# A change to a kernel

A Trainium2 kernel in Tile for eight cores. Each change is traced through the code before it is run; then its result is given, and at the end why.

## The inputs

From the reference program:

~~~python
D_MODEL = 1024
BATCH = 1
SEQ = 1024
DEPTH = 2
CTX_LEN = 256
GRID_W = 64
N_MIXERS = 3
MIXER_POOL = 0
MIXER_ATTN = 1
MIXER_RET = 2
POOL_WINDOWS = (2, 4, 8, 16)
POOL_GROUP = D_MODEL // 4
ATTN_HEADS = 8
ATTN_KV_HEADS = 2
ATTN_HEAD_DIM = D_MODEL // ATTN_HEADS
ATTN_GROUP = ATTN_HEADS // ATTN_KV_HEADS
Q_BLOCK = 128
ROPE_THETA = 10000.0
RET_HEADS = 4
RET_DK = D_MODEL // RET_HEADS
RET_DV = 2 * D_MODEL // RET_HEADS
RET_CHUNK = 128
D_FF = 2816
CONV_WIDTH = 3
EPS = 1e-6
kernel_name = 'hybrid_pool_gqa_retention_convffn_dit'
_drawn_inputs = setup_float32
def setup_float32(seed: int = 0) -> dict:
    key = jax.random.key(0)
    ks = jax.random.split(key, 22)
    n_pool, n_attn, n_ret = _layer_counts()
    d = D_MODEL
    def nrm(k, shape):
        return jax.random.normal(k, shape, jnp.float32)
    def w(k, shape, fan_in, gain=1.0):
        return nrm(k, shape) * (gain * fan_in ** -0.5)
    def ones_noise(k, shape):
        return 1.0 + 0.05 * nrm(k, shape)
    decay_base = jnp.asarray(np.log(2.0 ** (5 + np.arange(RET_HEADS)) - 1.0).astype(np.float32))
    return {
        'x': nrm(ks[0], (BATCH, SEQ, d)),
        'c': nrm(ks[1], (BATCH, d)),
        'ctx': nrm(ks[2], (BATCH, CTX_LEN, d)),
        'c_ctx': nrm(ks[3], (d,)),
        'ada_w': w(ks[4], (DEPTH, d, 6 * d), d, 0.5),
        'ada_b': 0.01 * nrm(ks[5], (DEPTH, 6 * d)),
        'norm_w': ones_noise(ks[6], (DEPTH, 2, d)),
        'pool_w': w(ks[7], (n_pool, 4, POOL_GROUP, POOL_GROUP), POOL_GROUP),
        'pool_b': 0.01 * nrm(ks[8], (n_pool, d)),
        'pool_scale': ones_noise(ks[9], (n_pool, d)),
        'attn_w_qkv': w(ks[10], (n_attn, d, (ATTN_HEADS + 2 * ATTN_KV_HEADS) * ATTN_HEAD_DIM), d),
        'attn_q_gain': ones_noise(ks[11], (n_attn, ATTN_HEAD_DIM)),
        'attn_k_gain': ones_noise(ks[12], (n_attn, ATTN_HEAD_DIM)),
        'attn_w_o': w(ks[13], (n_attn, ATTN_HEADS * ATTN_HEAD_DIM, d), ATTN_HEADS * ATTN_HEAD_DIM),
        'ret_w_in': w(ks[14], (n_ret, d, 2 * RET_HEADS * RET_DK + 2 * RET_HEADS * RET_DV), d),
        'ret_decay_logit': decay_base[None, None, :] + 0.1 * nrm(ks[15], (n_ret, 2, RET_HEADS)),
        'ret_gn_w': ones_noise(ks[16], (n_ret, RET_HEADS * RET_DV)),
        'ret_w_out': w(ks[17], (n_ret, RET_HEADS * RET_DV, d), RET_HEADS * RET_DV),
        'ffn_w_up': w(ks[18], (DEPTH, d, 2 * D_FF), d),
        'ffn_conv_w': w(ks[19], (DEPTH, CONV_WIDTH, 2 * D_FF), CONV_WIDTH),
        'ffn_conv_b': 0.01 * nrm(ks[20], (DEPTH, 2 * D_FF)),
        'ffn_w_down': w(ks[21], (DEPTH, D_FF, d), D_FF),
    }
def setup_float32(seed=0):
    import zlib
    import numpy as np
    out = dict(_drawn_inputs(seed))
    spreads = {}
    factors = {'ctx': 8.0,
     'c_ctx': 3.441,
     'ada_b': 3.839,
     'pool_b': 8.0,
     'pool_scale': 3.914,
     'attn_q_gain': 8.0,
     'attn_k_gain': 8.0,
     'ffn_conv_b': 8.0}
    for name, (base, spread) in spreads.items():
        noise = np.random.default_rng([zlib.crc32(name.encode()), seed]).standard_normal(out[name].shape)
        drawn = base * np.exp(spread * noise) if base else spread * noise
        out[name] = __import__('jax').numpy.asarray(drawn.astype(out[name].dtype))
    for name, factor in factors.items():
        out[name] = (out[name] * factor).astype(out[name].dtype)
    return out
def setup_inputs():
    return {k: jnp.asarray(v).astype(jnp.bfloat16) for k, v in setup_float32(0).items()}
~~~

## The kernel

This version passes the check below. Parts that the changes do not touch are left out, as marked.

~~~python
import numpy as np
import ml_dtypes
import concourse.bass as bass
from concourse import mybir
P = 128
D = 1024
KT = 8
R = 8
G8 = [list(range(8))]
FF = 2816
FS = FF // 8
MT = [(0, 128), (128, 128), (256, 96)]
EPS = 1e-6
WINS = (2, 4, 8, 16)
ACT = mybir.ActivationFunctionType
ALU = mybir.AluOpType
AX = mybir.AxisListType
BF = mybir.dt.bfloat16
F32 = mybir.dt.float32
def input_shard_spec():
    return {}
def _pool_tables():
    def block(s, starts, rows, t0s, n):
        out = np.zeros((R, P, 5, n), np.float32)
        for r in range(R):
            for i in range(n):
                t = t0s[r] + i
                for w, win in enumerate(WINS):
                    lo, hi = max(t - win // 2, 0), min(t + win // 2, s)
                    for u in range(lo, hi):
                        assert 0 <= u - starts[r] < rows
                        out[r, u - starts[r], w, i] += 1.0 / (hi - lo)
                    out[r, t - starts[r], w, i] -= 1.0
                out[r, t - starts[r], 4, i] = 1.0
        return out.reshape(R, P, 5 * n)
    a = block(1024, [56 * r for r in range(R)], 128, [64 * r for r in range(R)], 64)
    b = block(1024, [504 + 56 * r for r in range(R)], 128, [512 + 64 * r for r in range(R)], 64)
    c = block(256, [24 * r for r in range(R)], 88, [32 * r for r in range(R)], 32)
    t = np.concatenate([a, b, c], axis=2)
    return t.reshape(R * P, -1).astype(ml_dtypes.bfloat16)
def _rope_tables():
    inv = 10000.0 ** (-np.arange(0, 64, 2, dtype=np.float32) / 64.0)
    out = np.zeros((R, P, 2, 2, 2, 32), np.float32)
    for r in range(R):
        for p in range(P):
            t = (p // 64) * 512 + 64 * r + p % 64
            for axis, pos in enumerate((t // 64, t % 64)):
                ang = np.float32(pos) * inv
                out[r, p, 0, axis, :, :] = np.cos(ang)[None]
                out[r, p, 1, axis, 0, :] = -np.sin(ang)
                out[r, p, 1, axis, 1, :] = np.sin(ang)
    return out.reshape(R * P, 256)
def kernel(tc, ins, outs):
# ... lines 54 to 59 left out
    pid_act = nc.scalar.partition_id()
    from contextlib import ExitStack, contextmanager
    nb = [0]
    with ExitStack() as es:
        cst = es.enter_context(tc.sbuf_pool(name="cst", bufs=1))
        wp = es.enter_context(tc.sbuf_pool(name="wp", bufs=1))
        wk = es.enter_context(tc.sbuf_pool(name="wk", bufs=1))
        ps = es.enter_context(tc.psum_pool(name="ps", bufs=1))
        pre_es = es.enter_context(ExitStack())
# ... lines 69 to 71 left out
        def strict(*engines):
            traced = nc.cur_bb.bb.instructions
            start = len(traced)
            yield
            traced = nc.cur_bb.bb.instructions
            prev = {}
            for k, i in enumerate(traced):
                if i.engine in engines:
                    if k >= start and i.engine in prev:
                        tc.add_manual_dep(i, prev[i.engine].name, mybir.DependencyInfo(mybir.DependencyClass.NoSync, mybir.DependencyReason.DATA), reason="program order")
                    prev[i.engine] = i
        PE_, DV_, AC_ = mybir.EngineType.PE, mybir.EngineType.DVE, mybir.EngineType.Activation
        ring = {"banks": list(range(8)), "i": 0}
        def set_ring(banks):
            ring["banks"], ring["i"] = banks, 0
        def bank(shape, dt=F32, at=None):
            if at is None:
                at = ring["banks"][ring["i"] % len(ring["banks"])]
                ring["i"] += 1
            nb[0] += 1
            return ps.tile(shape, dt, name=f"bk{nb[0]}", offset=2048 * at)
        sp, ac = nc.sync, nc.scalar
        def after(later, earlier):
            tc.add_manual_dep(later.ins, earlier.ins.name, mybir.DependencyInfo(mybir.DependencyClass.Sync, mybir.DependencyReason.DATA), reason="load order")
        rows_c = pre.tile([16, P], BF, name="rows_c")
        sp.dma_start(out=rows_c[0:8, :], in_=ins["c"][0].rearrange("(k p) -> k p", p=P))
        ac.dma_start(out=rows_c[8:16, :], in_=ins["c_ctx"].rearrange("(k p) -> k p", p=P))
        ident = cst.tile([P, P], BF, name="ident")
        ac.dma_start(out=ident[:], in_=id_d[:, :])
        wa0 = pre.tile([P, KT, 640], BF, name="wa0")
        for c0, cn in ((0, 384), (384, 256)):
            sp.dma_start(
                out=wa0[:, :, c0 : c0 + cn],
                in_=ins["ada_w"][0][:, bass.ds(pid_sp * 640 + 1024 + c0, cn)].rearrange("(k p) n -> p k n", p=P),
            )
        xsc = pre.tile([P, D], BF, name="xsc")
        ac.dma_start(out=xsc[0:88, :], in_=ctx[0, bass.ds(pid_act * 24, 88), :])
        ptab = pre.tile([P, 800], BF, name="ptab")
        ac.dma_start(out=ptab[:], in_=pt_d[bass.ds(pid_act * P, P), :])
        xs0 = pre.tile([P, D], BF, name="xs0")
        ac.dma_start(out=xs0[:], in_=x[0, bass.ds(pid_act * 56, 128), :])
        rows1 = pre.tile([P, P], BF, name="rows1")
        sp.dma_start(out=rows1[0:96, :], in_=ins["ada_b"].rearrange("l (t p) -> (l t) p", p=P))
        sp.dma_start(out=rows1[96:128, :], in_=ins["norm_w"].rearrange("l j (t p) -> (l j t) p", p=P))
        rows2 = pre.tile([16, P], BF, name="rows2")
        sp.dma_start(out=rows2[0:8, :], in_=ins["pool_b"].rearrange("l (t p) -> (l t) p", p=P))
        sp.dma_start(out=rows2[8:16, :], in_=ins["pool_scale"].rearrange("l (t p) -> (l t) p", p=P))
        xs1 = pre.tile([P, D], BF, name="xs1")
        ac.dma_start(out=xs1[:], in_=x[0, bass.ds(pid_act * 56 + 504, 128), :])
        pw = pre.tile([P, 4, 2, 256], BF, name="pw")
        sp.dma_start(out=pw[:], in_=ins["pool_w"][0].rearrange("g (k p) n -> p g k n", p=P))
        rowsv = pre.tile([16, FS], BF, name="rowsv")
        for av in range(2):
            sp.dma_start(out=rowsv[8 * av : 8 * av + 6, :], in_=ins["ffn_conv_w"].rearrange("l q f -> (l q) f")[:, bass.ds(pid_sp * FS + av * FF, FS)])
            sp.dma_start(out=rowsv[8 * av + 6 : 8 * av + 8, :], in_=ins["ffn_conv_b"][:, bass.ds(pid_sp * FS + av * FF, FS)])
        wup = [wp.tile([P, KT, 2, FS], BF, name="wup0"), None]
        wdn = [wp.tile([P, 3, D], BF, name=f"wdn{l}") for l in range(2)]
        wqkv = wp.tile([P, KT, 1536], BF, tag="wq", name="wqkv")
        wo = wp.tile([P, KT, D], BF, tag="wo", name="wo")
        wa1 = wp.tile([P, KT, 768], BF, tag="wx", name="wa1")
        def load_up(l):
            r = []
            for av in range(2):
                r.append(sp.dma_start(
                    out=wup[l][:, :, av, :],
                    in_=ins["ffn_w_up"][l][:, bass.ds(pid_sp * FS + av * FF, FS)].rearrange("(k p) n -> p k n", p=P),
                ))
            return r
        def load_dn(l):
            return [
                sp.dma_start(
                    out=wdn[l][:, 0:2, :],
                    in_=ins["ffn_w_down"][l][bass.ds(pid_sp * FS, 256), :].rearrange("(i p) n -> p i n", p=P),
                ),
                sp.dma_start(out=wdn[l][0:96, 2, :], in_=ins["ffn_w_down"][l][bass.ds(pid_sp * FS + 256, 96), :]),
            ]
        ones = cst.tile([P, P], BF, name="ones")
        nc.vector.memset(ones[:], 1.0)
        ulat = cst.tile([P, 6, 1026], BF, name="ulat")
        uctx = cst.tile([P, 6, 258], BF, name="uctx")
        cvw = cst.tile([P, 3, 16], F32, name="cvw")
        nc.vector.memset(cvw[:], 0.0)
        ss = cst.tile([P, 3], F32, name="ss")
        nc.vector.memset(ss[:], 1.0)
        mhalf = cst.tile([P, 8], F32, name="mhalf")
        nc.vector.memset(mhalf[:], -0.5)
        rs = cst.tile([P, 3], F32, name="rs")
        I32 = mybir.dt.int32
        ROOT = float(D) ** 0.5
        def rsqrt(y, src, c1, c0, np_, n, tag):
            hv = wk.tile([P, 64], F32, tag="nr_h" + tag, bufs=2, name="hv")
            t = wk.tile([P, 64], F32, tag="nr_t" + tag, bufs=2, name="nt")
            w = wk.tile([P, 64], F32, tag="nr_w" + tag, bufs=2, name="nw")
            h_, t_, w_ = hv[0:np_, 0:n], t[0:np_, 0:n], w[0:np_, 0:n]
            nc.vector.tensor_scalar(h_, src, 0.5 * c1, 0.5 * c0, ALU.mult, ALU.add)
            nc.vector.tensor_scalar(y.bitcast(I32), h_.bitcast(I32), -0.5, float(0x5F3759DF - (1 << 22)), ALU.mult, ALU.add)
            nc.vector.tensor_tensor(t_, y, y, ALU.mult)
            nc.vector.tensor_tensor(t_, t_, h_, ALU.mult)
            nc.vector.scalar_tensor_tensor(w_, t_, 5.0 / 3.0, t_, ALU.subtract, ALU.mult)
            nc.vector.scalar_tensor_tensor(y, w_, 1.25, y, ALU.add, ALU.mult)
        def pw_rsqrt(y, src, c0, np_, n):
            nc.gpsimd.tensor_scalar(src, src, c0, None, ALU.add)
            nc.gpsimd.tensor_tensor(y, src, mhalf[0:np_, 0:n], ALU.pow)
        def gather(dst, src, pat, stream, sizes=None):
            with tc.collective(replica_groups=G8, shared_outs=[dst], sems=1, stream=stream) as cc:
                inc = cc.remote_dma_broadcast_einops(dst, src, remote_sem=cc.sems[0], repeat=pat, sizes=sizes)
                cc.wait_inc(cc.sems[0], inc, acquire=[dst])
        def alltoall(dst, src, pat, stream):
            with tc.collective(replica_groups=G8, shared_outs=[dst], sems=1, stream=stream) as cc:
                inc = cc.remote_dma_broadcast_einops(dst, src, remote_sem=cc.sems[0], rearrange=pat)
                cc.wait_inc(cc.sems[0], inc, acquire=[dst])
        def bc(ap2, n):
            return ap2.unsqueeze(2).to_broadcast([P, 8, n])
        def col(ap, b):
            return ap[:, :, 1 if b == 2 else 0]
        th = pre.tile([16, P], F32, name="th")
        nc.scalar.activation(th[:], rows_c[:], ACT.Tanh, scale=0.5)
        nc.vector.tensor_scalar(th[:], th[:], 0.5, 0.5, ALU.mult, ALU.add)
        sil = pre.tile([16, P], BF, name="sil")
# ... lines 191 to 193 left out
        cT = cst.tile([P, 2, KT], BF, name="cT")
        nc.vector.tensor_copy(cT[:].rearrange("p a b -> p (a b)"), cb[:])
        def ada_mm(wa, nt, nm):
            pa = bank([P, nt, 2])
            for t in range(nt):
                for k in range(KT):
                    nc.tensor.matmul(pa[:, t, :], wa[:, k, t * P : (t + 1) * P], cT[:, :, k], start=(k == 0), stop=(k == KT - 1))
            mine = cst.tile([P, nt, 2], F32, name=nm + "m")
            return mine, nc.vector.tensor_copy(mine[:], pa[:])
        m_0, ev_ada = ada_mm(wa0, 5, "a0")
        e0t = cst.tile([P, R, 5, 2], F32, name="a0e")
# ... lines 205 to 209 left out
        BN = [64, 64, 32]
        hA = [pre.tile([P, 8, n], BF, name=f"hA{b}") for b, n in enumerate(BN)]
        xT = [cst.tile([P, 8, n], F32, name=f"xT{b}") for b, n in enumerate(BN)]
        pps = {}
        def pool1(b, banks):
            xs, kr, n, off = blocks[b]
            scr = pre.tile([P, D], BF, tag="scr", bufs=2, name="scr")
# ... lines 217 to 224 left out
            pts = pre.tile([P, 256], BF, tag="pts", bufs=2, name="pts")
# ... lines 226 to 231 left out
        ORDER = (2, 0, 1)
# ... lines 233 to 240 left out
        v1 = cst.tile([P, P], F32, name="v1")
# ... lines 242 to 244 left out
        v2 = cst.tile([P, 16], F32, name="v2")
# ... lines 246 to 253 left out
        nw15 = cst.tile([P, 4, 8], F32, name="nw15")
        nc.vector.tensor_scalar(nw15[:].rearrange("p a b -> p (a b)"), v1[:, 96:128], 1.5, None, ALU.mult)
        nc.vector.tensor_scalar(nw15[:, 0, :], v1[:, 96:104], ROOT, None, ALU.mult)
        def modA(eng, dst, scv, l, j):
            eng.scalar_tensor_tensor(dst, scv, 1.0, bc(nw15[:, 2 * l + j, :], 2), ALU.add, ALU.mult)
        m0 = cst.tile([P, 40, 2], F32, name="m0")
        A01 = cst.tile([P, 8, 2], F32, name="A01")
        nc.vector.tensor_tensor(m0[:], e0, v1[:, 8:48].unsqueeze(2).to_broadcast([P, 40, 2]), ALU.add)
        modA(nc.vector, A01[:], m0[:, 0:8, :], 0, 0)
        Gs = cst.tile([P, 8, 2], F32, name="Gs")
        Gb = cst.tile([P, 8, 2], F32, name="Gb")
        A02 = cst.tile([P, 8, 2], F32, name="A02")
        B02b = cst.tile([P, 8, 2], BF, name="B02b")
        g02 = cst.tile([P, 8, 2], F32, name="g02")
        nc.gpsimd.tensor_tensor(Gs[:], m0[:, 8:16, :], bc(v2[:, 8:16], 2), ALU.mult)
        nc.gpsimd.tensor_tensor(Gb[:], Gs[:], bc(v2[:, 0:8], 2), ALU.mult)
        def norm_sums(b, sq=None, dts=(0, 8)):
            n = BN[b]
            if sq is None:
                sq = wk.tile([P, 8, 64], BF, tag="sq", bufs=2, name="sq")
            nc.scalar.activation(sq[:, dts[0] : dts[1], 0:n], xT[b][:, dts[0] : dts[1], :], ACT.Square)
            return sq
        def n_xa(b, A):
            xa = wk.tile([P, 8, 64], F32, tag="xa", bufs=2, name="xa")
            nc.gpsimd.tensor_tensor(xa[:, :, 0 : BN[b]], xT[b][:], bc(col(A, b), BN[b]), ALU.mult)
            return xa
        def n_sums(b, A, sq, at=None, pss=None, xa=None):
            n = BN[b]
            if pss is None:
                pss = bank([P, n], at=at)
            for dt in range(8):
                nc.tensor.matmul(pss[:], ones[:], sq[:, dt, 0:n], start=(dt == 0), stop=(dt == 7))
            return pss, xa or n_xa(b, A)
        def n_chain(b, s_):
            n = BN[b]
            rr = wk.tile([P, 64], F32, tag="rr", bufs=2, name="rr")
            rsqrt(rr[:, 0:n], s_[0][:], 1.0 / D, EPS, P, n, "")
            return rr[:, 0:n].unsqueeze(1).to_broadcast([P, 8, n])
        def n_fin(b, s_, rb, h, B=None, eng=None):
            n = BN[b]
            xa = s_[1]
            if B is None:
                return nc.vector.tensor_tensor(h, xa[:, :, 0:n], rb, ALU.mult)
            nc.vector.tensor_tensor(xa[:, :, 0:n], xa[:, :, 0:n], rb, ALU.mult)
            return eng.tensor_tensor(h, xa[:, :, 0:n], bc(col(B, b), n), ALU.add)
        def hbuf(b):
            n = BN[b]
            return wk.tile([P, 8, n], BF, tag=f"h{n}", bufs=2, name="h")
        def exbuf(shape, name):
            return wk.tile(shape, BF, tag="ex", bufs=5, name=name)
        def pool_z(b, at):
            n = BN[b]
            z = bank([P, 8, n], at=at)
            for g in range(4):
                for m in range(2):
                    for k in range(2):
                        nc.tensor.matmul(z[:, 2 * g + m, :], pw[:, g, k, m * P : (m + 1) * P], hA[b][:, 2 * g + k, :], start=(k == 0), stop=(k == 1))
            return z
        def pool_h(b):
            nc.vector.tensor_tensor(hA[b][:], pps[b][:], bc(col(A01, b), BN[b]), ALU.mult)
        def pool_b(b):
            nc.gpsimd.tensor_tensor(xT[b][:], xT[b][:], bc(col(Gb, b), BN[b]), ALU.add)
        def pool_s(b, z):
            n = BN[b]
            tmp = wk.tile([P, 8, 64], F32, tag="tmp", bufs=2, name="tmp")
            nc.vector.tensor_tensor(tmp[:, :, 0:n], z[:], bc(col(Gs, b), n), ALU.mult)
            return tmp
        def pool_x(b, tmp):
            nc.vector.tensor_tensor(xT[b][:], xT[b][:], tmp[:, :, 0 : BN[b]], ALU.add)
        has = {b: exbuf([P, R, 8, BN[b]], "ha") for b in ORDER}
        h2, h0, h1_ = hbuf(2), hbuf(0), hbuf(1)
        def ag(b, h):
            gather(has[b][:], h[:], "R p k f -> S p R k f", f"h{b}")
        with strict(PE_, DV_, AC_):
            pool_h(2)
            z2 = pool_z(2, 0)
# ... lines 330 to 352 left out
        def convcol(l, q, av, i, mp):
            c0 = 8 * av + (3 * l + q if q < 3 else 6 + l)
            return cvw[0:mp, i, c0 : c0 + 1]
        def taps(l, q0, q1):
            return cvw[:].rearrange("p i (a e) -> p i a e", a=2)[:, :, :, q0:q1]
        def up_bias(l, Bb):
            bu = cst.tile([P, 3, 2, 2], F32, name=f"bu{l}")
            bc_ = cst.tile([P, 3, 2, 2], F32, name=f"bc{l}")
            nc.gpsimd.memset(bu[:, 2, :, :], 0.0)
            def mm(n, pb):
                i, av = divmod(n, 2)
                f0, mp = MT[i]
                for k in range(KT):
                    nc.tensor.matmul(pb[0:mp, 0:2], wup[l][:, k, av, f0 : f0 + mp], Bb[:, k, :], start=(k == 0), stop=(k == KT - 1))
            def ev(n, pb):
                i, av = divmod(n, 2)
                mp = MT[i][1]
                nc.vector.tensor_copy(bu[0:mp, i, av, :], pb[0:mp, 0:2])
            def fin():
                nc.vector.tensor_tensor(bc_[:], bu[:], taps(l, 3 * l + 1, 3 * l + 2).to_broadcast([P, 3, 2, 2]), ALU.mult)
                nc.vector.tensor_tensor(bc_[:], bc_[:], taps(l, 6 + l, 7 + l).to_broadcast([P, 3, 2, 2]), ALU.add)
                return bu, bc_
            return mm, ev, fin
        def patch(l, act):
            pr = wk.tile([P, 3, 2, 3], F32, tag="pt_p", bufs=1, name="pt_p")
            uv = ulat[:].rearrange("p (i a) t -> p i a t", a=2)[:, :, :, 511:514]
            pin(nc.vector.tensor_tensor(pr[:], uv, taps(l, 3 * l, 3 * l + 3), ALU.mult))
            r = wk.tile([P, 3, 2], F32, tag="pt_r", bufs=1, name="pt_r")
            pin(nc.vector.tensor_reduce(r[:], pr[:], AX.X, ALU.add))
            pin(nc.vector.tensor_tensor(r[:], r[:], taps(l, 6 + l, 7 + l).squeeze(3), ALU.add))
            yield
            t = wk.tile([P, 3], F32, tag="pt_t", bufs=1, name="pt_t")
            pin(nc.scalar.activation(t[:], r[:, :, 0], ACT.Tanh, scale=0.5))
            yield
            pin(nc.vector.tensor_tensor(r[:, :, 1], r[:, :, 0], r[:, :, 1], ALU.mult))
            pin(nc.vector.scalar_tensor_tensor(act[:, :, 511], t[:], 1.0, r[:, :, 1], ALU.add, ALU.mult))
            yield
        def up(l, b, ha, bu, hook=None, mid={}):
            n = BN[b]
            nt = n * R
            nv = 511 if b == 0 else nt
            ci = 1 if b == 2 else 0
            u, t0 = (uctx, 0) if b == 2 else (ulat, 512 * b)
            act = wk.tile([P, 3, nt], BF, tag=f"act{nt}", bufs=(2 if nt == 512 else 1), name="act")
            nc_ = [None]
            evs = []
            def finish_pair(i, mp, cv):
                tt = wk.tile([P, 512], BF, tag="tt", bufs=2, name="tt")
                nc.scalar.activation(tt[0:mp, 0:nv], cv[0], ACT.Tanh, scale=0.5)
                nc.gpsimd.tensor_tensor(cv[1], cv[0], cv[1], ALU.mult)
                nc.vector.scalar_tensor_tensor(act[0:mp, i, 0:nv], tt[0:mp, 0:nv], 1.0, cv[1], ALU.add, ALU.mult)
            pend = None
            for i, (f0, mp) in enumerate(MT):
                cv = []
                for av in range(2):
                    pu = bank([P, R, n])
                    for k in range(KT):
                        nc.tensor.matmul(pu[0:mp], wup[l][:, k, av, f0 : f0 + mp], ha[:, :, k, :], start=(k == 0), stop=(k == KT - 1))
                    if callable(bu):
                        bu = bu()
                    if (i, av) in mid:
                        mid[(i, av)]()
                    pf = pu[0:mp].rearrange("p r f -> p (r f)")
                    uu = u[0:mp, 2 * i + av, :]
                    evs.append(nc.scalar.activation(uu[:, 1 + t0 : 1 + t0 + nt], pf, ACT.Identity, bias=bu[0][0:mp, i, av, ci : ci + 1]))
                    last = hook if i == 2 and av == 1 else None
                    if last:
                        next(last)
                    c = wk.tile([P, 512], BF, tag=f"cv{av}", bufs=2, name="cv")
                    o = c[0:mp, 0:nv]
                    nc.scalar.activation(o, pf[:, 0:nv], ACT.Identity, bias=bu[1][0:mp, i, av, ci : ci + 1], scale=convcol(l, 1, av, i, mp))
                    if pend is not None and av == 0:
                        finish_pair(*pend)
                    if last:
                        next(last)
                    nc.vector.scalar_tensor_tensor(o, uu[:, t0 : t0 + nv], convcol(l, 0, av, i, mp), o, ALU.mult, ALU.add)
                    if last:
                        next(last)
                    nc.vector.scalar_tensor_tensor(o, uu[:, t0 + 2 : t0 + 2 + nv], convcol(l, 2, av, i, mp), o, ALU.mult, ALU.add)
                    cv.append(o)
                pend = (i, mp, cv)
            finish_pair(*pend)
            return act, evs
        def down(l, b, act, g, cc, sems, rec, dve=(3, 7), hooks={}, late=0, red=None):
            n = BN[b]
            ci = 1 if b == 2 else 0
            part = wk.tile([P, R, 8, n], BF, tag="ex", bufs=5, name="part")
            pys = {}
            def mm(dt, c0, c1):
                py = pys[dt][:].rearrange("p r f -> p (r f)")
                for i, (f0, mp) in enumerate(MT):
                    nc.tensor.matmul(py[:, c0:c1], wdn[l][0:mp, i, dt * P : (dt + 1) * P], act[0:mp, i, c0:c1], start=(i == 0), stop=(i == 2), skip_group_check=bool(late))
            def evac(dt):
                py = pys[dt]
                if dt in dve:
                    nc.vector.tensor_scalar(part[:, :, dt, :], py[:], g[:, dt, ci : ci + 1], None, ALU.mult)
                else:
                    nc.scalar.activation(part[:, :, dt, :], py[:], ACT.Copy, scale=g[:, dt, ci : ci + 1])
            pn = 8 // max(len(sems), 1)
            for dt in range(8):
                pys[dt] = bank([P, R, n])
                if dt < late:
                    mm(dt, 0, 511)
                    if dt == late - 1:
                        for d in range(late):
                            mm(d, 511, 512)
                            evac(d)
                else:
                    mm(dt, 0, R * n)
                    evac(dt)
                if dt in hooks:
                    hooks[dt]()
                if sems and dt % pn == pn - 1:
                    d0 = dt + 1 - pn
                    sem = sems[dt // pn]
                    inc = cc.remote_dma_broadcast_einops(rec[:, :, d0 : dt + 1, :], part[:, :, d0 : dt + 1, :], remote_sem=sem, rearrange="R p S d f -> S p R d f")
                    cc.wait_inc(sem, inc, acquire=[rec[:, :, d0 : dt + 1, :]])
            if red is not None:
                with tc.collective(replica_groups=G8, shared_outs=[red[:]], shared_ins=[part[:]], sems=1, stream="rd") as c2:
                    inc = c2.remote_dma_broadcast_einops(red[:], part[:], remote_sem=c2.sems[0], reduce="R p S d f -> S p d f", op=ALU.add)
                    c2.wait_inc(c2.sems[0], inc, acquire=[red[:]], acquire_for_writing=[part[:]])
        def a2a(rec, n, stream):
            return tc.collective(replica_groups=G8, shared_outs=[rec[:]], sems=n, stream=stream)
        def fold(b, rec, dts=(0, 8)):
            d0, d1 = dts
            psum = bank([P, d1 - d0, BN[b]])
            for r in range(R):
                nc.tensor.matmul(psum[:], ident[:], rec[:, r, d0:d1, :], start=(r == 0), stop=(r == R - 1))
            return psum
        def fold_add(b, rec, dts=(0, 8)):
            x_ = xT[b][:, dts[0] : dts[1], :]
            nc.vector.tensor_tensor(x_, x_, fold(b, rec, dts)[:], ALU.add)
        set_ring([0, 1, 2, 3, 4, 5])
        st = {}
        def b1_sums():
            st["s1"] = n_sums(1, A02, st["sq1"], 6)
            rb = n_chain(1, st["s1"])
            n_fin(1, st["s1"], rb, h1_[:])
            ag(1, h1_)
        with strict(PE_, DV_, AC_):
            mm0, ev0, fin0 = up_bias(0, B02b)
            pb0 = bank([P, 6, 2])
            for n in range(6):
                mm0(n, pb0[:, n, :])
            for n in range(6):
                ev0(n, pb0[:, n, :])
            bu0 = fin0()
            z1 = pool_z(1, 6)
            tmp1 = pool_s(1, z1)
            pool_x(1, tmp1)
            st["sq1"] = norm_sums(1)
        with strict(PE_):
            act2, ev2 = up(0, 2, has[2], bu0, mid={(0, 1): b1_sums})
        pre_es.close()
# ... lines 507 to 510 left out
        rope = att.tile([P, 2, P], F32, name="rope")
        gains = att.tile([P, 2, P], BF, name="gains")
        with strict(PE_):
            act0, ev0 = up(0, 0, has[0], bu0)
        l1 = sp.dma_start(out=wa1[:], in_=ins["ada_w"][1][:, bass.ds(pid_sp * 768, 768)].rearrange("(k p) n -> p k n", p=P))
        after(l1, ev0[0])
        for d in (
            sp.dma_start(out=rope[:], in_=rp_d[bass.ds(pid_sp * P, P), :].rearrange("p (a b) -> p a b", a=2)),
            sp.dma_start(out=gains[:, 0, :], in_=ins["attn_q_gain"][:, :].to_broadcast([P, P])),
            sp.dma_start(out=gains[:, 1, :], in_=ins["attn_k_gain"][:, :].to_broadcast([P, P])),
        ):
            after(d, ev0[1])
        for j in (2, 0, 1):
            d = sp.dma_start(out=wqkv[:, :, 512 * j : 512 * j + 512], in_=ins["attn_w_qkv"][0][:, 512 * j : 512 * j + 512].rearrange("(k p) n -> p k n", p=P))
            after(d, ev0[{2: 1, 0: 3, 1: 5}[j]])
        e1t = cst.tile([P, R, 6, 2], F32, name="a1e")
        def ada1():
            m_1, _ = ada_mm(wa1, 6, "a1")
            gather(e1t[:], m_1[:], "R p t c -> S p R t c", "g0")
        with strict(PE_):
            act1, ev1 = up(0, 1, has[1], bu0, hook=patch(0, act0), mid={(0, 0): ada1})
        e1 = e1t[:].rearrange("p r t c -> p (r t) c")
        for j in range(2):
            l2 = sp.dma_start(out=wo[:, :, 512 * j : 512 * j + 512], in_=ins["attn_w_o"][0][:, 512 * j : 512 * j + 512].rearrange("(k p) n -> p k n", p=P))
            after(l2, ev1[2 * j])
        m1 = cst.tile([P, 48, 2], F32, name="m1")
        nc.gpsimd.tensor_tensor(m1[:], e1, v1[:, 48:96].unsqueeze(2).to_broadcast([P, 48, 2]), ALU.add)
        A11 = cst.tile([P, 8, 2], F32, name="A11")
        A12 = cst.tile([P, 8, 2], F32, name="A12")
        for A_, c0, j in ((A11, 8, 0), (A12, 32, 1)):
            nc.gpsimd.tensor_scalar(A_[:], m1[:, c0 : c0 + 8, :], 1.0, None, ALU.add)
            nc.gpsimd.tensor_tensor(A_[:], A_[:], bc(nw15[:, 2 + j, :], 2), ALU.mult)
        g11 = m1[:, 16:24, :]
        B11 = m1[:, 0:8, :]
        B12b = cst.tile([P, 8, 2], BF, name="B12b")
        nc.gpsimd.tensor_copy(B12b[:], m1[:, 24:32, :])
        g12 = cst.tile([P, 8, 2], F32, name="g12")
        nc.gpsimd.tensor_scalar(g12[:], m1[:, 40:48, :], 0.5, None, ALU.mult)
        wup[1] = wp.tile([P, KT, 2, FS], BF, tag="wx", name="wup1")
        cosq = att.tile([P, 2, P], F32, name="cosq")
        sinq = att.tile([P, 2, P], F32, name="sinq")
# ... lines 552 to 558 left out
        identf = att.tile([P, P], F32, name="identf")
        nc.gpsimd.tensor_copy(identf[:], ident[:])
        onesf = att.tile([P, P], F32, name="onesf")
        nc.gpsimd.memset(onesf[:], 1.0)
        h1 = att.tile([P, 8, 128], BF, name="h1")
        h1c = att.tile([P, 8, 32], BF, name="h1c")
        kl = att.tile([P, 256], BF, name="kl")
        vl = att.tile([P, 256], BF, name="vl")
        kc = att.tile([P, 64], BF, name="kc")
        kcA = att.tile([P, R, 64], BF, name="kcA")
        vc = att.tile([32, 256], BF, name="vc")
        vcA = att.tile([P, 2, 256], BF, name="vcA")
        qT = att.tile([P, 2, 8, 64], BF, name="qT")
        def q_sums(pq, np_, nh):
            sq = att.tile([P, P], F32, tag="qsq", bufs=1, name="qsq")
            s = att.tile([P, 8], F32, tag="qs", bufs=2, name="qs")
            for h in range(nh):
                nc.scalar.activation(sq[0:np_, :], pq[:, h * P : (h + 1) * P], ACT.Square, accum_out=s[0:np_, h : h + 1])
            pw_rsqrt(s[0:np_, 4 : 4 + nh], s[0:np_, 0:nh], P * EPS, np_, nh)
            return s
        def q_rope(pq, np_, nh, w, roped, eng=nc.vector):
            t = att.tile([P, 256], F32, tag="qt", bufs=3, name="qt")
            tv = t[0:np_, 0 : nh * P].rearrange("p (h f) -> p h f", h=nh)
            pv = pq.rearrange("p (h f) -> p h f", h=nh)
            if not roped:
                nc.vector.tensor_tensor(tv, pv, gains[0:np_, w, :].unsqueeze(1).to_broadcast([np_, nh, P]), ALU.mult)
                return tv
            nc.vector.tensor_tensor(tv, pv, cosq[0:np_, w, :].unsqueeze(1).to_broadcast([np_, nh, P]), ALU.mult)
            t2 = att.tile([P, 256], F32, tag="qt2", bufs=2, name="qt2")
            p5 = pq.rearrange("p (h a z f) -> p h a z f", h=nh, a=2, z=2)
            t5 = t2[0:np_, 0 : nh * P].rearrange("p (h a z f) -> p h a z f", h=nh, a=2, z=2)
            s4 = sinq[0:np_, w, :].rearrange("p (a z f) -> p a z f", a=2, z=2)
            for hf in range(2):
                nc.vector.tensor_tensor(t5[:, :, :, hf, :], p5[:, :, :, 1 - hf, :], s4[:, :, hf, :].unsqueeze(1).to_broadcast([np_, nh, 2, 32]), ALU.mult)
            eng.tensor_tensor(t[0:np_, 0 : nh * P], t[0:np_, 0 : nh * P], t2[0:np_, 0 : nh * P], ALU.add)
            return tv
        def q_pool(tv, s):
            o = att.tile([P, 256], BF, tag="qo", bufs=4, name="qo")
            nc.gpsimd.tensor_tensor(o[:].rearrange("p (h f) -> p h f", h=2), tv, s[:, 4:6].unsqueeze(2).to_broadcast([P, 2, P]), ALU.mult)
            return o
        def q_out(tv, s, np_, nh, scale):
            o = att.tile([P, 256], BF, tag="qo", bufs=4, name="qo")
            nc.vector.scalar_tensor_tensor(o[0:np_, 0 : nh * P].rearrange("p (h f) -> p h f", h=nh), tv, scale, s[0:np_, 4 : 4 + nh].unsqueeze(2).to_broadcast([np_, nh, P]), ALU.mult, ALU.mult)
            return o
        def proj(h, np_, c0, cn, at=None):
            p = bank([np_, cn], at=at)
            for k in range(KT):
                nc.tensor.matmul(p[:], h[:, k, :], wqkv[:, k, c0 : c0 + cn], start=(k == 0), stop=(k == KT - 1))
            return p
        def headT(o, np_, nh, at=None):
            t = bank([P, nh, np_], BF, at=at)
            for h in range(nh):
                nc.tensor.transpose(t[:, h, :], o[0:np_, h * P : (h + 1) * P], ident[0:np_, 0:np_])
            return t
        def warm(n, at=None):
            p = bank([P, 512], at=at)
            for k in range(n):
                nc.tensor.matmul(p[:], ident[:], wqkv[:, k % KT, 0:512], start=True, stop=True)
        def ctx_fold():
            nc.vector.tensor_tensor(xT[2][:], xT[2][:], red2[:], ALU.add)
            st["sqc"] = norm_sums(2)
        def ctx_norm():
            s_ = n_sums(2, A11, st["sqc"])
            n_fin(2, s_, n_chain(2, s_), h1c[:], B11, nc.gpsimd)
        RP = float(P) ** 0.5
        kA = vA = None
        with strict(PE_, DV_, AC_, mybir.EngineType.Pool):
            red2 = wk.tile([P, 8, 32], BF, tag="red2", bufs=1, name="red2")
# ... lines 627 to 649 left out
        with strict(PE_, DV_, AC_):
# ... lines 651 to 660 left out
            def q_proj():
                pq.append(proj(h1, P, 256 * len(pq), 256, (4, 0, 6, 7)[len(pq)]))
            with tc.collective(replica_groups=G8, shared_outs=[kcA[:], vcA[:], kA[:], vA[:]], sems=3, stream="h1") as cc:
# ... lines 664 to 670 left out
                i4 = cc.remote_dma_broadcast_einops(kA[:], kl[:], remote_sem=cc.sems[2], repeat="R p f -> S p R f")
                cc.wait_inc(cc.sems[1], i3, acquire=[kcA[:]])
                cc.wait_inc(cc.sems[2], i4, acquire=[kA[:]])
                cc.wait_inc(cc.sems[0], i1 + i2, acquire=[vcA[:], vA[:]])
            def q_norm1(eng=nc.vector):
                j = len(sq_)
                sq_.append(q_sums(pq[j][:], P, 2))
                return q_rope(pq[j][:], P, 2, 0, True, eng)
            def q_norm():
                tv_ = q_norm1()
                return q_out(tv_, sq_[-1], P, 2, 1.0)
            def q_copy(j, tq):
                return nc.scalar.copy(qT[:, :, 2 * j : 2 * j + 2, :], tq[:].rearrange("p h (b t) -> p b h t", b=2))
# ... lines 684 to 692 left out
        U = [dict() for _ in units]
        SS = []
        NA = 7
        def scores(n):
            b, kv, hp = units[n]
            if n < 2:
                SS.append(ps.tile([P, 3072], BF, name=f"S{n}", offset=6144 * n))
            S = SS[n % 2][:].bitcast(F32)
# ... lines 701 to 706 left out
            mx = att.tile([P, 4], F32, tag="mx", bufs=3, name="mx")
# ... lines 708 to 710 left out
        def expo(n):
            u = U[n]
            pr = att.tile([P, 1280], BF, tag="pr", bufs=2, name="pr")
            nc.scalar.activation(pr[:], u["S"][:, 0:1280], ACT.Exp, bias=u["mx"][:, 0:1], accum_out=u["mx"][:, 1:2])
            u["pr"] = pr
        def recip(n):
            u = U[n]
            nc.vector.reciprocal(u["mx"][:, 2:3], u["mx"][:, 1:2])
            dg = att.tile([P, P], F32, tag="dg", bufs=2, name="dg")
            nc.gpsimd.tensor_scalar(dg[:], identf[:], u["mx"][:, 2:3], None, ALU.mult)
            u["dg"] = dg
        bias_mm, bias_ev, bias_fin = up_bias(1, B12b)
        def transp(n):
            u = U[n]
            pT = att.tile([P, 10, P], BF, tag="pT", bufs=2, name="pT")
            pa_ = bank([P, 1024], BF, at=6)
            pa = pa_[:, 0 : NA * P].rearrange("p (a b) -> p a b", a=NA)
            u["spare"] = pa_[:, NA * P : 1024].bitcast(F32)
            pb = SS[n % 2][:, 2560:3072]
            for t in range(NA, 10):
                nc.tensor.transpose(pb[:, (t - NA) * P : (t - NA + 1) * P], u["pr"][:, t * P : (t + 1) * P], ident[:])
            for t in range(NA):
                nc.tensor.transpose(pa[:, t, :], u["pr"][:, t * P : (t + 1) * P], ident[:])
            nc.scalar.copy(pT[:, NA:10, :].rearrange("p a b -> p (a b)"), pb[:, 0 : (10 - NA) * P])
            if n < 6:
                bias_mm(n, u["spare"])
# ... lines 737 to 744 left out
        def pv_div(n):
            U[n]["po"] = bank([P, 2, P], at=7 if n < 7 else 2)
            nc.tensor.matmul(U[n]["po"][:, 1, :], onesf[:], U[n]["dg"][:], start=True, stop=True)
        def pv(n):
            u = U[n]
            b, kv, hp = units[n]
            for q, kt in enumerate(list(range(NA, 10)) + list(range(NA))):
                lv = vA[:, kt, kv * P : (kv + 1) * P] if kt < 8 else vcA[:, kt - 8, kv * P : (kv + 1) * P]
                nc.tensor.matmul(u["po"][:, 0, :], lv, u["pT"][:, kt, :], start=(q == 0), stop=(q == 9))
        def rcopy(n):
            rc = att.tile([P, P], F32, tag="rc", bufs=1, name="rc")
            nc.scalar.copy(rc[:], U[n]["po"][:, 1, :])
            U[n]["rc"] = rc
        def outn(n):
            u = U[n]
            b, kv, hp = units[n]
            nc.vector.tensor_tensor(oTs[b][:, 4 * kv + 2 * hp : 4 * kv + 2 * hp + 2, :].rearrange("p h f -> p (h f)"), u["po"][:, 0, :], u["rc"][:], ALU.mult)
        def oproj(b, at, hs=(0, 8), py=None):
            oT = oTs[b]
            if py is None:
                py = bank([P, 8, 64], at=at)
            for dt in range(8):
                for h in range(*hs):
                    nc.tensor.matmul(py[:, dt, :], wo[:, h, dt * P : (dt + 1) * P], oT[:, h, :], start=(h == 0 and (dt == 0 or hs == (0, 8))), stop=(h == 7), skip_group_check=hs != (0, 8))
            return py
        def oadd(b, py, eng=nc.vector):
            tmp = wk.tile([P, 8, 64], F32, tag="tmp", bufs=2, name="tmp")
            nc.vector.tensor_tensor(tmp[:], py[:], bc(col(g11, b), 64), ALU.mult)
            eng.tensor_tensor(xT[b][:], xT[b][:], tmp[:], ALU.add)
        keep = {}
        s0 = []
        oTs = [att.tile([P, 8, 64], BF, name=f"oT{b}") for b in range(2)]
        has = [exbuf([P, R, 8, 64], "ha") for b in range(2)]
        h0, h1_ = hbuf(0), hbuf(1)
        with tc.collective(replica_groups=G8, shared_outs=[has[0][:], has[1][:]], sems=3, stream="h0") as cc:
            with strict(PE_, DV_, AC_, mybir.EngineType.Pool):
                for d in load_up(1) + load_dn(1):
                    after(d, ev_q)
# ... lines 783 to 793 left out
                def norm0():
                    rb = n_chain(0, s0)
                    for h_, eng in ((0, nc.vector), (1, nc.gpsimd)):
                        k0, k1 = 4 * h_, 4 * h_ + 4
                        eng.tensor_tensor(h0[:, k0:k1, :], s0[1][:, k0:k1, :], rb[:, k0:k1, :], ALU.mult)
                        inc = cc.remote_dma_broadcast_einops(has[0][:, :, k0:k1, :], h0[:, k0:k1, :], remote_sem=cc.sems[h_], repeat="R p k f -> S p R k f")
                        cc.wait_inc(cc.sems[h_], inc, acquire=[has[0][:, :, k0:k1, :]])
                for n in range(8):
                    transp(n)
# ... lines 803 to 815 left out
                        rcopy(n - 1)
                        outn(n - 1)
                    if n == 5:
                        sq0 = norm_sums(0)
                    if n < 7:
                        recip(n + 1)
                pv_div(6)
                pv(6)
                pv_div(7)
                pv(7)
                rcopy(6)
                outn(6)
                py = oproj(1, 0, (0, 6))
                rcopy(7)
                outn(7)
                keep["bu1"] = bias_fin()
                oproj(1, 0, (6, 8), py)
                oadd(1, py)
                sq1 = norm_sums(1)
            set_ring([2, 3, 4, 5, 6, 7, 0, 1])
            def first():
                s1 = n_sums(1, A12, sq1)
                rb = n_chain(1, s1)
                n_fin(1, s1, rb, h1_[:])
                inc = cc.remote_dma_broadcast_einops(has[1][:], h1_[:], remote_sem=cc.sems[2], repeat="R p k f -> S p R k f")
                cc.wait_inc(cc.sems[2], inc, acquire=[has[1][:]])
                return keep["bu1"]
            with strict(PE_):
                act0, _ = up(1, 0, has[0], first)
        with strict(PE_):
            act1, _ = up(1, 1, has[1], keep["bu1"], hook=patch(1, act0))
        fins = [wp.tile([64, R, D], BF, tag=("wq", "wo")[b], name="fin") for b in range(2)]
        fos = [wk.tile([64, D], BF, tag="xa", bufs=2, name="fo") for b in range(2)]
        def final_rows(b, rec, h, nh):
            dn = 8 // nh
            d0 = h * dn
            c0, c1 = d0 * P, (d0 + dn) * P
            xb = wk.tile([P, 8, 64], BF, tag="xb", bufs=2, name="xb")
            nc.vector.tensor_tensor(xb[:, 0:dn, :], xT[b][:, d0 : d0 + dn, :], fold(b, rec, (d0, d0 + dn))[:], ALU.add)
            tf = bank([64, dn, P], BF)
            for dt in range(dn):
                nc.tensor.transpose(tf[:, dt, :], xb[:, dt, :], ident[:])
            nc.scalar.copy(fos[b][:, c0:c1], tf[:].rearrange("p a b -> p (a b)"))
        rec0, rec1 = exbuf([P, R, 8, 64], "rec"), exbuf([P, R, 8, 64], "rec")
        with strict(PE_, DV_, AC_, mybir.EngineType.Pool):
            with tc.collective(replica_groups=G8, shared_outs=[rec0[:], rec1[:], fins[0][:], fins[1][:]], sems=6, stream="r0") as cc:
                down(1, 0, act0, g12, cc, cc.sems[0:1], rec0, dve=(), late=4)
                down(1, 1, act1, g12, cc, cc.sems[1:3], rec1, dve=(1, 3, 5, 7))
                for q, (b, h, nh) in enumerate(((0, 0, 1), (1, 0, 2), (1, 1, 2))):
                    final_rows(b, (rec0, rec1)[b], h, nh)
                    c0, c1 = h * D // nh, (h + 1) * D // nh
                    inc = cc.remote_dma_broadcast_einops(fins[b][:, :, c0:c1], fos[b][:, c0:c1], remote_sem=cc.sems[3 + q], repeat="R p f -> S p R f")
                    cc.wait_inc(cc.sems[3 + q], inc, acquire=[fins[b][:, :, c0:c1]])
                    sp.dma_start(out=out[0, 512 * b : 512 * b + 512, c0:c1].rearrange("(r p) f -> p r f", p=64), in_=fins[b][:, :, c0:c1])
~~~

## The check

Each version is built for the chip and then run in the instruction-level simulator with its race detector on. The run must end, and the outputs must be finite and agree with the reference within bounds. A version can fail by a data race, a semaphore race, a deadlock, NaN or inf, wrong values, a read of memory that it has not written, or a refusal by the build. The simulator fills memory that was never written with NaN and refuses most reads of bytes that still belong to an earlier tile. Tile gives a tile its slot at its first write; tiles of one tag take their slots in the order in which the code first writes them, while other ready work may be reordered; a deadlock over slots is found when the kernel is built.

## Change 1, to the kernel above

~~~diff
--- before.py
+++ after.py
@@ -2,6 +2,7 @@
 import ml_dtypes
 import concourse.bass as bass
 from concourse import mybir
+from concourse.replica_groups import CoreAddress, get_dma_mask_from_physical, logical_to_physical_core_id
 P = 128
 D = 1024
 KT = 8
@@ -433,7 +434,7 @@
                 pend = (i, mp, cv)
             finish_pair(*pend)
             return act, evs
-        def down(l, b, act, g, cc, sems, rec, dve=(3, 7), hooks={}, late=0, red=None):
+        def down(l, b, act, g, cc, sems, rec, dve=(3, 7), hooks={}, late=0, red=None, cuts=None):
             n = BN[b]
             ci = 1 if b == 2 else 0
             part = wk.tile([P, R, 8, n], BF, tag="ex", bufs=5, name="part")
@@ -449,6 +450,7 @@
                 else:
                     nc.scalar.activation(part[:, :, dt, :], py[:], ACT.Copy, scale=g[:, dt, ci : ci + 1])
             pn = 8 // max(len(sems), 1)
+            cuts = cuts or [pn * (q + 1) for q in range(len(sems))]
             for dt in range(8):
                 pys[dt] = bank([P, R, n])
                 if dt < late:
@@ -462,11 +464,11 @@
                     evac(dt)
                 if dt in hooks:
                     hooks[dt]()
-                if sems and dt % pn == pn - 1:
-                    d0 = dt + 1 - pn
-                    sem = sems[dt // pn]
-                    inc = cc.remote_dma_broadcast_einops(rec[:, :, d0 : dt + 1, :], part[:, :, d0 : dt + 1, :], remote_sem=sem, rearrange="R p S d f -> S p R d f")
-                    cc.wait_inc(sem, inc, acquire=[rec[:, :, d0 : dt + 1, :]])
+                if dt + 1 in cuts:
+                    q = cuts.index(dt + 1)
+                    d0 = cuts[q - 1] if q else 0
+                    inc = cc.remote_dma_broadcast_einops(rec[:, :, d0 : dt + 1, :], part[:, :, d0 : dt + 1, :], remote_sem=sems[q], rearrange="R p S d f -> S p R d f")
+                    cc.wait_inc(sems[q], inc, acquire=[rec[:, :, d0 : dt + 1, :]])
             if red is not None:
                 with tc.collective(replica_groups=G8, shared_outs=[red[:]], shared_ins=[part[:]], sems=1, stream="rd") as c2:
                     inc = c2.remote_dma_broadcast_einops(red[:], part[:], remote_sem=c2.sems[0], reduce="R p S d f -> S p d f", op=ALU.add)
@@ -846,24 +848,37 @@
             act1, _ = up(1, 1, has[1], keep["bu1"], hook=patch(1, act0))
         fins = [wp.tile([64, R, D], BF, tag=("wq", "wo")[b], name="fin") for b in range(2)]
         fos = [wk.tile([64, D], BF, tag="xa", bufs=2, name="fo") for b in range(2)]
-        def final_rows(b, rec, h, nh):
-            dn = 8 // nh
-            d0 = h * dn
-            c0, c1 = d0 * P, (d0 + dn) * P
+        def final_out(b, xb, d0, d1, copy):
+            tf = bank([64, d1 - d0, P], BF)
+            for dt in range(d1 - d0):
+                nc.tensor.transpose(tf[:, dt, :], xb[:, dt, :], ident[:])
+            copy(fos[b][:, d0 * P : d1 * P], tf[:].rearrange("p a b -> p (a b)"))
+        def final_rows(b, rec, d0, d1):
             xb = wk.tile([P, 8, 64], BF, tag="xb", bufs=2, name="xb")
-            nc.vector.tensor_tensor(xb[:, 0:dn, :], xT[b][:, d0 : d0 + dn, :], fold(b, rec, (d0, d0 + dn))[:], ALU.add)
-            tf = bank([64, dn, P], BF)
-            for dt in range(dn):
-                nc.tensor.transpose(tf[:, dt, :], xb[:, dt, :], ident[:])
-            nc.scalar.copy(fos[b][:, c0:c1], tf[:].rearrange("p a b -> p (a b)"))
+            nc.vector.tensor_tensor(xb[:, 0 : d1 - d0, :], xT[b][:, d0:d1, :], fold(b, rec, (d0, d1))[:], ALU.add)
+            final_out(b, xb, d0, d1, nc.scalar.copy)
         rec0, rec1 = exbuf([P, R, 8, 64], "rec"), exbuf([P, R, 8, 64], "rec")
-        with strict(PE_, DV_, AC_, mybir.EngineType.Pool):
-            with tc.collective(replica_groups=G8, shared_outs=[rec0[:], rec1[:], fins[0][:], fins[1][:]], sems=6, stream="r0") as cc:
-                down(1, 0, act0, g12, cc, cc.sems[0:1], rec0, dve=(), late=4)
-                down(1, 1, act1, g12, cc, cc.sems[1:3], rec1, dve=(1, 3, 5, 7))
-                for q, (b, h, nh) in enumerate(((0, 0, 1), (1, 0, 2), (1, 1, 2))):
-                    final_rows(b, (rec0, rec1)[b], h, nh)
-                    c0, c1 = h * D // nh, (h + 1) * D // nh
-                    inc = cc.remote_dma_broadcast_einops(fins[b][:, :, c0:c1], fos[b][:, c0:c1], remote_sem=cc.sems[3 + q], repeat="R p f -> S p R f")
-                    cc.wait_inc(cc.sems[3 + q], inc, acquire=[fins[b][:, :, c0:c1]])
-                    sp.dma_start(out=out[0, 512 * b : 512 * b + 512, c0:c1].rearrange("(r p) f -> p r f", p=64), in_=fins[b][:, :, c0:c1])
+        rec = (rec0, rec1)
+        pieces = ((0, 0, 4), (0, 4, 8), (1, 0, 4), (1, 4, 6), (1, 6, 8))
+        with tc.collective(replica_groups=G8, shared_outs=[rec0[:], rec1[:], fins[0][:], fins[1][:]], sems=10, stream="r0") as cc:
+            with strict(PE_, DV_, AC_, mybir.EngineType.Pool):
+                down(1, 0, act0, g12, cc, cc.sems[0:2], rec0, dve=(4, 6), late=4)
+                xb0 = wk.tile([P, 8, 64], BF, tag="xb", bufs=2, name="xb")
+                for r in range(R):
+                    o = xT[0][:, 0:4, :] if r < R - 1 else xb0[:, 0:4, :]
+                    nc.vector.tensor_tensor(o, xT[0][:, 0:4, :], rec0[:, r, 0:4, :], ALU.add)
+                down(1, 1, act1, g12, cc, cc.sems[2:5], rec1, dve=(), hooks={6: lambda: final_out(0, xb0, 0, 4, nc.vector.tensor_copy)}, cuts=[4, 6, 8])
+                for b, d0, d1 in pieces[1:]:
+                    final_rows(b, rec[b], d0, d1)
+            for arm in tc.SwitchCoreId([mybir.EngineType.Pool], n=128):
+                me = arm.logical % R
+                phys = [logical_to_physical_core_id(arm.logical - me + r, arm.node_id_4) for r in range(R)]
+                masks = [get_dma_mask_from_physical(p, phys[0]) for p in phys]
+                root = CoreAddress.from_physical(phys[0])
+                for q, (b, d0, d1) in enumerate(pieces):
+                    cc.remote_dma(fins[b][:, me, d0 * P : d1 * P], fos[b][:, d0 * P : d1 * P], remote_sem=cc.sems[5 + q], pid=root.pnc, routing_id=root.rid, dma_engine_mask=masks[me])
+                if me == 0:
+                    for q, (b, d0, d1) in enumerate(pieces):
+                        cc.wait_inc(cc.sems[5 + q], sum(m.bit_count() for m in masks), acquire=[fins[b][:, :, d0 * P : d1 * P]])
+            for b, d0, d1 in pieces:
+                sp.dma_start(out=out[0, 512 * b : 512 * b + 512, d0 * P : d1 * P].rearrange("(r p) f -> p r f", p=64), in_=fins[b][:, :, d0 * P : d1 * P])
~~~

### Trace

1. The hunks, in order.
   - The imports gain `CoreAddress`, `get_dma_mask_from_physical` and `logical_to_physical_core_id`.
   - `down` gains `cuts`. It defaults to `pn * (q + 1)` and selects the dt ranges of `part`/`rec` and the semaphore `sems[q]`.
   - `final_rows` is split. `final_out(b, xb, d0, d1, copy)` transposes into a bank and copies into `fos`. `final_rows(b, rec, d0, d1)` takes tile bounds.
   - The tail collective goes from 6 to 10 sems: `0:2` for rec0, `2:5` for rec1, `5..9` for the final pieces.
   - `xb0` (tag "xb", bufs 2) takes x plus eight rec0 slices on DVE. Its transposes run as a hook at dt 6.
   - The final broadcasts to all cores become `cc.remote_dma` to one root, inside `tc.SwitchCoreId`. The waits sit under `if me == 0`. The five output DMAs stand after the collective, outside any condition.

2. Does `cuts` keep the old meaning for callers that do not pass it? With one semaphore pn = 8, so cuts = [8]: at dt 7, q = 0, d0 = 0, as before. With two, pn = 4 and cuts = [4, 8]: dt 3 sends 0:4 and dt 7 sends 4:8. With no semaphores, `cuts or [...]` gives an empty list and `dt + 1 in cuts` is never true, so `sems[q]` is never indexed. For [4, 6, 8]: dt 3 gives 0:4 on sems[0], dt 5 gives d0 = 4 so 4:6 on sems[1], dt 7 gives 6:8 on sems[2]. Every dt is sent once, each range on its own semaphore. That closes.

3. Is `part` complete when `down(1, 0, ..., late=4)` sends 0:4 at dt 3? For dt 0..2 only `mm(dt, 0, 511)` runs. At dt 3 the inner loop runs `mm(d, 511, 512)` and `evac(d)` for d = 0..3, and the cut test comes after it. For dt 4..7, `evac(dt)` precedes the test at dt 7. `dve=(4, 6)` moves two evacuations to DVE, which reads PSUM and writes bf16 to SBUF; that is legal. Closed by the position of `if dt + 1 in cuts`.

4. Is the sum right? `rec0[:, r, 0:4, :]` is [P, 4, 64], and `xT[0][:, 0:4, :]` and `xb0[:, 0:4, :]` match it. For r = 0..6 the target is xT[0] in fp32, in place. At r = 7 the target is xb0 in bf16, which therefore holds x plus all eight slices. `final_rows(0, rec0, 4, 8)` later reads xT[0][:, 4:8], which the loop never touched. Nothing is added twice. The values are right.

5. Do the "xb" slots turn without a cycle? First writes in order are xb0 in slot 0, piece (0,4,8) in slot 1, (1,0,4) in slot 0, (1,4,6) in slot 1 and (1,6,8) in slot 0. xb0 is last read by the hook's transposes, traced inside `down(1, 1)`, before any `final_rows`. No writer precedes the reader it must wait for.

6. Can the strict order deadlock across cores? DVE's rec0 adds wait for semaphore 0, fed by every core's `down(1, 0)` send of 0:4. On each core those sends are issued before the adds. The hook makes PE wait for DVE at dt 6, and DVE there needs only rec0. rec1's sends of 0:4 and 4:6 are issued earlier, and 6:8 follows the hook. No send sits behind a wait that needs that same send. No cycle appears.

7. PSUM: `final_out` takes `bank([64, d1 - d0, P], BF)`. With four tiles this is 4 × 128 × 2 = 1024 bytes, within one 2 KiB bank. `nc.vector.tensor_copy` reads bf16 from PSUM and writes SBUF `fos`; by the Trainium skill's page "PSUM — Partial Sum Buffer" VectorE reads PSUM in any dtype at element alignment. The fold banks are [P, 4, 64] or [P, 2, 64] fp32, 1024 or 512 bytes. The banks are shared by tiles, and ring reuse is ordered by the tile accesses. Closed.

8. Who receives the final pieces? In the arm, `phys` lists the eight cores of the group, and `root = CoreAddress.from_physical(phys[0])`. Each core sends `fos[b]` to `fins[b][:, me, ...]` with `pid=root.pnc`. For me = 0, 3 and 7 the destinations are rows 0, 3 and 7 on the same root. The root waits for `sum(m.bit_count() for m in masks)` on sems 5..9, one per piece. All eight rows of each piece arrive on the root, and each semaphore has a single wait. How `remote_dma` counts against the mask is builder behaviour; the total follows the same masks that are passed.

9. What do `fins` hold on cores 1 to 7? Every writer of `fins` must be listed. `wp.tile([64, R, D], BF, tag=("wq", "wo")[b], name="fin")` writes nothing. The removed call was `remote_dma_broadcast_einops(fins[b]..., repeat="R p f -> S p R f")`, which filled every core's copy, followed by an unconditional `cc.wait_inc(cc.sems[3 + q], ...)`. The new sends go only to `root`, and the only `wait_inc` with `acquire=[fins...]` is under `if me == 0`. On core 3, no local instruction and no peer writes fins[0] or fins[1].

10. Who reads them there? `for b, d0, d1 in pieces: sp.dma_start(out=out[0, ...], in_=fins[b][:, :, d0 * P : d1 * P]...)` lies outside the `SwitchCoreId` loop and outside `me == 0`. Every core's SP issues all five. On core 3 the first reads fins[0][:, :, 0:512], 64 partitions × 8 rows × 512 columns. fins[0] takes tag "wq", the slot of `wqkv`, and fins[1] takes tag "wo", the slot of `wo`. Those bytes were last written under the names wqkv and wo.

11. Is there a closing line? An output used only from core 0 would not remove the read: the DMA still executes on the other seven. `shared_outs` makes fins a destination but moves no data. Tile may see the acquire in one arm as the tile's write and so build the DMA, yet at run time cores 1 to 7 take arms without it. Nothing closes this.

12. Are the remaining sends ordered? They are traced on Pool after the strict block. `fos` is written by ACT and, for piece 0, by DVE; Tile tracks those writes before the sends. On the root the output DMAs follow the Pool waits through the acquire. The root's path looks sound.

13. The forecast. The root's values should be right. On seven of the eight cores the output DMAs read `fins`, whose bytes still belong to `wqkv` and `wo`, on every schedule. That is met before any comparison of values, so the refused read ranks first; a wrong or NaN output on those cores would only follow it. The remaining doubt is whether the simulator, given an acquire present in one arm, treats the tile as written on every core.

Verdict before the run: it reads memory that it has not written, or goes out of bounds (chance of passing: 30 in 100).

### Result

The version read memory that it had not written, or went out of bounds.

~~~text
concourse.bass_interp.WorkerFailure: Worker process crashed during simulation: 3 (exit code 1), 5 (exit code 1), 6 (exit code 1), 7 (exit code 1), 8 (exit code 1)
Worker 3 raised RuntimeError: Attempt to read data for sbuf tensor fin_2189 (id: 282) accessed memory that's potentially conflicting with
- wqkv_145 (line 130, id: 20)
(The other workers' errors are in this exception's `raised`, and on stderr.)
~~~

## Trying a fix

Steps 9 and 10 already found this fault. Worker 3's message names fin_2189 (id: 282) over wqkv_145 (line 130, id: 20): the tag "wq" slot that step 10 follows into the unconditional output DMAs, on a core that `root` is not. The stores belong under `me == 0`, with SP in the switch.

~~~diff
--- before.py
+++ after.py
@@ -871,5 +871,5 @@
                 for b, d0, d1 in pieces[1:]:
                     final_rows(b, rec[b], d0, d1)
-            for arm in tc.SwitchCoreId([mybir.EngineType.Pool], n=128):
+            for arm in tc.SwitchCoreId([mybir.EngineType.Pool, mybir.EngineType.SP], n=128):
                 me = arm.logical % R
                 phys = [logical_to_physical_core_id(arm.logical - me + r, arm.node_id_4) for r in range(R)]
@@ -881,4 +881,3 @@
                     for q, (b, d0, d1) in enumerate(pieces):
                         cc.wait_inc(cc.sems[5 + q], sum(m.bit_count() for m in masks), acquire=[fins[b][:, :, d0 * P : d1 * P]])
-            for b, d0, d1 in pieces:
-                sp.dma_start(out=out[0, 512 * b : 512 * b + 512, d0 * P : d1 * P].rearrange("(r p) f -> p r f", p=64), in_=fins[b][:, :, d0 * P : d1 * P])
+                        sp.dma_start(out=out[0, 512 * b : 512 * b + 512, d0 * P : d1 * P].rearrange("(r p) f -> p r f", p=64), in_=fins[b][:, :, d0 * P : d1 * P])
~~~

Only the root now executes the five stores, each waiting for its own arm's count on `cc.sems[5 + q]`, so no core reads rows that nobody sent. New risks: SP must branch in the switch, and cores 1 to 7 leave `out` unwritten, which fails if the check compares every core's output. The mask sum as the remote count was also never reached by the failing run and may hide a second fault. Chance of passing: 66 in 100.

The patched version passed the check.

The pass confirms that the arm's counts on sems 5 to 9 are met and that the check accepts `out` left unwritten by seven cores; it was not run on a chip. The patch cures the fault and keeps every send to the root. It gives up only the stores of those seven cores. "Never reached by the failing run" is unsupported: the message prints worker 3's error alone and does not say how far the root got.

## Why change 1 failed

The rule comes from the check's description and the message: most reads of bytes that still belong to an earlier tile are refused, and the output DMA's read of `fins` is one of them. Before the change, `remote_dma_broadcast_einops` with `repeat=` filled `fins` on every core, and each core's output DMAs waited for those rows through `acquire=`, so the stores needed no condition.

On a chip, non-root cores would store stale weights into their own `out`. Whether anyone reads those copies is not printed; the patched version leaves them unwritten by these DMAs.

The trace in hindsight. The forecast was right. Steps 9 and 10 decided it.

Step 12 is false in "On the root the output DMAs follow the Pool waits": by default `cc.wait_inc` executes no Pool wait; the SP reads themselves wait through `acquire=`. Its conclusion for the root stands. Step 1 is false in "stand after the collective": the loop of output DMAs is indented inside `with tc.collective(...)`, after the switch; that they stand outside any condition is true, and that is what the forecast rests on.

Step 8 left the mask count to builder behaviour; the patched version keeps that sum and passes, so the doubt closes for the simulator. Step 13's doubt, whether an acquire in one arm counts as a write everywhere, is settled: the read was refused.

To carry over. When a broadcast to all cores becomes a send to one root, check that every later reader of the destination, including output DMAs on another queue, runs only on a core where the bytes that it reads have been written.
